# A change to a kernel

A Trainium2 kernel in raw Bass. Each change is traced through the code before it is run; then its result is given, and at the end why.

## The inputs

From the reference program:

~~~python
D_MODEL = 2048
BATCH = 1
SEQ = 256
DEPTH = 1
GRID_W = 64
CTX_LEN = 256
EPS = 1e-6
RWKV_HEADS = 16
RWKV_HEAD = 64
RWKV_DIM = RWKV_HEADS * RWKV_HEAD
DECAY_LORA = 96
AAA_LORA = 96
GATE_LORA = 256
N_DIR = 2
DECAY_SCALE = math.exp(-0.5)
LNX_EPS = 64e-5
MLA_HEADS = 16
Q_LORA = 512
KV_LORA = 512
QK_NOPE = 128
QK_ROPE = 64
V_HEAD = 128
ROPE_THETA = 10000.0
ATTN_SCALE = (QK_NOPE + QK_ROPE) ** -0.5
Q_BLOCK = 128
D_FF = 5632
CONV_W = 3
N_BRANCH = 2
RWKV_IN = 3 * RWKV_DIM + N_DIR * DECAY_LORA + N_DIR * AAA_LORA + GATE_LORA
MLA_IN = Q_LORA + KV_LORA + QK_ROPE
GATE_IN = N_BRANCH * D_MODEL
D_IN = RWKV_IN + MLA_IN + GATE_IN
RWKV_SPLITS = [RWKV_DIM, 2 * RWKV_DIM, 3 * RWKV_DIM,
               3 * RWKV_DIM + N_DIR * DECAY_LORA,
               3 * RWKV_DIM + N_DIR * (DECAY_LORA + AAA_LORA)]
DEPTH_2 = 2
D_POOL = D_MODEL // 2
D_ATTN = D_MODEL // 2
D_MIX = D_POOL + D_ATTN
POOL_WINDOWS = (2, 4, 8, 16)
N_POOL_GROUPS = len(POOL_WINDOWS)
O_POOL_V = 0
def setup_inputs(seed=0):
    out = dict(first_inputs(seed))
    for name, value in second_inputs(seed + 1).items():
        if name != "x":
            out[name + "_2"] = value
    return out
def setup_inputs(seed=0):
    import zlib
    import numpy as np
    out = dict(_drawn_inputs(seed))
    spreads = {}
    factors = {'norm_mix_pre': 4.66,
     'norm_mix_post': 8.0,
     'norm_ffn_pre': 6.715,
     'norm_ffn_post': 8.0,
     'rwkv_k_k': 46.211,
     'rwkv_k_a': 6.018,
     'rwkv_lnx_w': 38.494,
     'rwkv_lnx_b': 37.079,
     'mla_q_norm': 8.0,
     'mla_kv_norm': 8.0,
     'gate_b': 8.0,
     'ffn_conv_b': 8.0,
     'norm_w_2': 4.159,
     'pool_scale_2': 6.495,
     'q_norm_w_2': 8.0,
     'k_norm_w_2': 8.0,
     'lambda_q1_2': 3.711,
     'lambda_k1_2': 23.709,
     'lambda_k2_2': 7.969,
     'subln_w_2': 42.324}
    for name, (base, spread) in spreads.items():
        noise = np.random.default_rng([zlib.crc32(name.encode()), seed]).standard_normal(out[name].shape)
        drawn = base * np.exp(spread * noise) if base else spread * noise
        out[name] = __import__('jax').numpy.asarray(drawn.astype(out[name].dtype))
    for name, factor in factors.items():
        out[name] = (out[name] * factor).astype(out[name].dtype)
    return out
~~~

## The kernel

This version passes the check below. Parts that the changes do not touch are left out, as marked.

~~~python
from contextlib import ExitStack
import numpy as np
import concourse.bass as bass
from concourse import mybir
F32 = mybir.dt.float32
F32R = mybir.dt.float32r
ACT = mybir.ActivationFunctionType
ALU = mybir.AluOpType
AX = mybir.AxisListType
P = 128
D = 2048
DC = D // P
TOK = 256
T2 = 2 * TOK
N = 512
EPS = 1e-6
RW = 1024
LORA = 96
# ... lines 19 to 29 left out
HL = 4
# ... lines 31 to 37 stand in the diff
          ("rwkv", 8, 0, 0, 0), ("gate", 8, 16, 4, 3), ("rproj", 4, 8, 4, 3), ("mproj", 4, 16, 4, 3),
          ("wout", 4, 16, 4, 3), ("ffn0", 1, 32, 8, 6), ("ffn", 10, 48, 8, 18), ("ffn1", 1, 16, 0, 12)]
# ... lines 40 to 42 left out
def _bases():
# ... lines 44 to 47 left out
        c, b, d = c + n * nc_, b + n * nb, d + n * nd
# ... lines 49 to 62 stand in the diff
       ("mu", 30), ("b_ada_2", 96), ("norm_2", 32), ("pool_scale", 16), ("qn_2", 2), ("kn_2", 2),
# ... lines 64 to 127 left out
def head_constants():
    c = np.zeros((P, HCOLS), np.float32)
    half, row = np.arange(P) // 64, np.arange(P) % 32
    for i, n in enumerate("qk"):
        c[np.arange(P), HOFF["sum_" + n] + 2 * i + half] = 1
        c[:, HOFF["spread_" + n]:HOFF["spread_" + n] + P] = row[:, None] == 2 * i + half[None, :]
    c[:, HOFF["sum_o"]] = 1
    c[:, HOFF["spread_o"]:HOFF["spread_o"] + P] = (row == 0)[:, None]
# ... lines 136 to 141 stand in the diff
    def then(self, ins):
        ins.then_inc(self.sem, 1)
        self.n += 1
        self.eng.wait_ge(self.sem, self.n)
def build(nc, A, out):
    ctx = ExitStack()
    with ctx:
# ... lines 149 to 151 left out
        def sb(name, shape, kb, dt=F32):
            return nc.alloc_sbuf_tensor_at(name, shape, dt, offset=SBUF0 + int(kb * 1024))
# ... lines 154 to 165 left out
        mod1 = sb("mod1", [P, 96, 2], 67)
        mod2 = sb("mod2", [P, 96, 2], 67.75)
        gain = sb("gain", [P, DC, 2], 68.5)
# ... lines 169 to 174 left out
        D0 = 70
# ... lines 176 to 203 left out
        pad = sb("pad", [P, 4, 2, TOK + 2], D0 + 106)
# ... lines 205 to 211 stand in the diff
        wl = sb("wl", [P, 2, T2], D0 + 64)
# ... lines 213 to 292 left out
        v2 = sb("v2", [P, 4, N], D0 + 112)
        pr = sb("pr", [P, 3, 2, T2], D0 + 120)
        red_a = [sb(f"red_a{i}", [P, HALF], D0 + 112 + 4 * i) for i in range(2)]
# ... lines 296 to 301 stand in the diff
        rope2 = sb("rope2", [P, 2, TOK], D0 + 128)
# ... lines 303 to 317 left out
        def V(name, i=0, n=1):
            return vec[:, VOFF[name] + i:VOFF[name] + i + n]
# ... lines 320 to 331 left out
        ada_in = [sem(f"ada_in{i}") for i in range(ADA_RAW)]
# ... lines 333 to 339 left out
        red_done = sem("red_done")
        cond_in = sem("cond_in")
        cond_ready = sem("cond_ready")
        cond_st = sem("cond_st")
        cond_in2 = sem("cond_in2")
        cond_in3 = sem("cond_in3")
# ... lines 346 to 373 left out
        o_saved = sem("o_saved")
# ... lines 375 to 469 left out
        cond_keep = nc.dram_tensor("cond_keep", (P, 2, D), F32, kind="Internal").ap()
# ... lines 471 to 473 left out
        def _(sp):
# ... lines 475 to 485 left out
            sp.dma_start(cT[:, :, :, :], A["cT"]).then_inc(const_in, 16)
            sp.dma_start(vec[:, :], A["vec"]).then_inc(const_in, 16)
            sp.dma_start(con[:, 0:CFIRST], A["consts"][:, 0:CFIRST]).then_inc(const_in, 16)
            def ada_group(g):
                col = (g + 4) % ADA_HEAD * N
                for kh in range(8):
# ... lines 492 to 494 left out
                    sp.dma_start(ada_head[:, kh, :, :], A["w_ada"][256 * kh:256 * kh + 256, col:col + N].rearrange("(a p) n -> p a n", p=P)).then_inc(ada_hin[kh], 16)
# ... lines 496 to 500 left out
            sp.dma_start(con[:, CFIRST:CCOLS], A["consts"][:, CFIRST:CCOLS]).then_inc(const_in, 16)
# ... lines 502 to 507 left out
            with sp.Fori(0, 4) as it:
                col = sp.snap(it * N + RW)
                seg(cols(w_in, col), C0["kv"] + it * 16, 0, 16)
            with sp.Fori(0, 2) as it:
                col = sp.snap(it * N)
# ... lines 513 to 515 left out
            with sp.Fori(0, 8) as it:
                col = sp.snap(it * N + GATE0)
                seg(cols(w_in, col), C0["gate"] + it * 16, 0, 16)
            for name, w in (("rproj", "w_rwkv_proj"), ("mproj", "w_mla_proj"), ("wout", "w_out")):
                n = 8 if name == "rproj" else 16
                with sp.Fori(0, 4) as it:
                    col = sp.snap(it * N)
# ... lines 523 to 529 left out
            with sp.Fori(0, 10) as it:
                c = C0["ffn"] + it * 48
                col, r0, r1 = sp.snap(it * N + N), sp.snap(it * N), sp.snap(it * N + 256)
# ... lines 533 to 536 left out
            for l in range(2):
                w = A["w_in_2"][l]
                def pairs(name, col0):
                    with sp.Fori(0, 2) as it:
                        col = sp.snap(it * N + col0)
# ... lines 542 to 550 left out
                with sp.Fori(0, 4) as it:
                    col = sp.snap(it * N)
# ... lines 553 to 558 left out
        def _(pool):
# ... lines 560 to 568 stand in the diff
                if not isinstance(it, int) or it > 0 or c >= ADA_RAW:
                    pool.wait_ge(ada_used, 8 * ADA_PAIR * it + c - ADA_RAW + 1 + 8 * ADA_HEAD)
                if not isinstance(it, int):
                    pool.sem_inc(pool_gate, 1)
# ... lines 573 to 588 stand in the diff
                    else:
                        pool.dma_start(rkv[p_ * 4 - 16 + m, :, TOK:T2], sh_out[:, m, 0:TOK]).then_inc(sh_st[m], 16)
                for m in range(4):
# ... lines 592 to 605 stand in the diff
                pool.dma_start(pv[:, 0:7], A["pvec"][bass.ds(r0, 1), :, :].rearrange("o p t -> p (o t)")).then_inc(rw_in, 16)
            def lora_in(f0):
                pool.dma_start(lw2[0:LORA, 0:2, :], A["w2"][:, :, bass.ds(f0, P)]).then_inc(rw_in, 16)
                pool.dma_start(lw2[0:LORA, 2:4, :], A["a2"][:, :, bass.ds(f0, P)]).then_inc(rw_in, 16)
# ... lines 610 to 617 left out
            pool.wait_ge(red_done, RED_EARLY)
            for c in range(ADA_RAW):
                ada_half("w_ada", ADA_HEAD * N, 0, 0, c)
# ... lines 621 to 648 stand in the diff
            with pool.Fori(0, 7) as it:
                pair(it, pool.snap, False)
            pair(7, int, True)
            pool.wait_ge(rw_dve, len(FIRST_DVE) + 8 * len(RW_DVE))
            pool.dma_start(pv2[:, :], A["pvec2"][8, :, :]).then_inc(rw_in2, 16)
# ... lines 654 to 658 left out
            pool.dma_start(cond_l[:, :, :], cond_keep).then_inc(cond_in2, 16)
            pool.wait_ge(ada_used, 8 * (ADA_HEAD + 8 * ADA_PAIR))
            pool.wait_ge(w_used, C0["gate"] + 8)
# ... lines 662 to 667 left out
            pool.dma_start(x1[:, :, :], A["xT"][:, :, TOK:T2]).then_inc(x1_in, 16)
# ... lines 669 to 671 left out
            pool.wait_ge(red_done, RED_LATE)
            pool.dma_start(xall[:, :, 0:TOK], A["ctx_2T"]).then_inc(crow_in, 16)
            pool.dma_start(hcon[:, :], A["hconsts"]).then_inc(hcon_in, 16)
            pool.wait_ge(hcon_in, 16)
            pool.wait_ge(crow_in, 16)
            for l in range(2):
# ... lines 678 to 684 left out
                pool.dma_start(pw[:, :, :, :], A["pool_w"][l].rearrange("g (k p) n -> p g k n", p=P)).then_inc(pw_in, 16)
                pool.wait_ge(pw_in, 16 * l + 16)
                if l == 0:
                    pool.dma_start(cond_a[:, :, :], cond_keep).then_inc(cond_in3, 16)
                    reduce_in(RED_LATE, RED_TURN, red_a)
                    pool.wait_ge(cond_in3, 16)
# ... lines 691 to 698 stand in the diff
# ... lines 699 to 705 left out
        def _(pe):
            def ada_mm(kh, src):
                for kk in range(2):
                    for nh in range(2):
                        t = 32 * (2 * kk + nh)
                        mm = pe.matmul(PS[4][t:t + 32, 0:256], sc[:, 2 * kh + kk, :], src[:, kk, nh * 256:nh * 256 + 256],
                                       start=(kh == 0), stop=(kh == 7), tile_position=(0, t))
# ... lines 713 to 719 stand in the diff
            def ada_final(g):
                pe.wait_ge(ada_out, g + 1)
                for m in range(2):
                    mm = pe.transpose(PS[4][:, 256 + m * P:256 + m * P + P], ada_sb[:, m * P:m * P + P], ident)
                mm.then_inc(ada_fin, 1)
# ... lines 725 to 760 left out
            def head_group(g):
                if g:
                    pe.wait_ge(mod_ready, g)
                for kh in range(8):
                    pe.wait_ge(ada_hin[kh], 16 * g + 16)
# ... lines 766 to 776 left out
            def shifts(k):
# ... lines 778 to 789 left out
            pe.wait_ge(mod_ready, ADA_HEAD)
# ... lines 791 to 874 left out
            def lora(m, k, slot):
# ... lines 876 to 921 left out
            for it in range(8):
# ... lines 923 to 929 left out
                def ada(j, *khs):
                    for kh in khs:
                        ada_half(it, j, kh)
# ... lines 933 to 1034 left out
                    pe.wait_ge(rw_dve, at(FIRST_DVE, "I0"))
# ... lines 1036 to 1042 stand in the diff
                turn(b_s[0], "tb0")
# ... lines 1044 to 1050 stand in the diff
                level_b(1, 2)
# ... lines 1052 to 1058 stand in the diff
                level_b(0, 3)
                def kn_ready():
# ... lines 1061 to 1067 stand in the diff
                level_xy(0, 3)
                act_at("ta1")
# ... lines 1070 to 1096 stand in the diff
                    pe.wait_ge(lora_act, 4)
                for k in range(2):
# ... lines 1099 to 1119 stand in the diff
                        for h in range(2):
                            mm = pe.matmul(PS[(7, 5)[d]][HS[h], ch(i % 2)], g1t[d][HS[h], SCAN[d][i], :], state(d, i)[HS[h], :], start=True, stop=True)
                        done(mm, f"Z{d}{i}")
# ... lines 1123 to 1131 stand in the diff
                        c = SCAN[d][i] - 4
# ... lines 1133 to 1198 left out
            for l in range(2):
# ... lines 1200 to 1231 left out
                def heads(it):
                    c, b0 = C0[f"qkv{'ab'[it]}{l}"], B0[f"qkv{'ab'[it]}{l}"]
                    def norms(k):
# ... lines 1235 to 1245 left out
                        if k in (6, 12):
                            half = k // 12
                            pe.wait_ge(at_act[l], at(AT_ACT[l], f"sq{4 * half + 3}", it))
# ... lines 1249 to 1325 left out
        def _(act):
            own = Own(act, act_own)
            def hi(c0, lcs, width=N):
                for lc in lcs:
                    c = c0 + lc
                    if lc % 2 == 0:
                        act.wait_ge(raw_in[(lc // 2) % RAW], 2 * c0 + 16 * (lc // 8 + 1))
                    if not isinstance(c, int) or c >= HL:
                        act.wait_ge(w_used, c - HL + 1)
                    act.activation(whi[:, lc % HL, 0:width], raw[:, (lc // 2) % RAW, lc % 2, 0:width], ACT.Copy).then_inc(w_hi, 1)
            def ada_take(g):
                act.wait_ge(ada_used, g * 8 + 8)
                act.activation(ada_sb[:, :], PS[4][:, 0:256], ACT.Copy).then_inc(ada_out, 1)
# ... lines 1339 to 1348 left out
            def root(n, dst, bank, width, steps=None):
                act.wait_ge(n_mm, M0[n + 1] if steps is None else M0[n] + steps)
                act.activation(dst, PS[bank][:, 0:dst.shape[-1]], ACT.Sqrt, bias=C("eps", 0, 1), scale=1.0 / width).then_inc(n_std, 1)
# ... lines 1352 to 1477 left out
            for it in range(4):
                c = C0["kv"] + it * 16
                if it == 0:
# ... lines 1481 to 1490 left out
# ... lines 1491 to 1501 stand in the diff
# ... lines 1502 to 1562 left out
            for it in range(8):
# ... lines 1564 to 1623 left out
# ... lines 1624 to 1637 stand in the diff
# ... lines 1638 to 1640 left out
            for half, dst in enumerate((g_rwkv, g_mla)):
                for it in range(4):
                    c, d0 = C0["gate"] + half * 64 + it * 16, D1["gate"] + half * 12 + it * 3
                    if half == 0 and it == 0:
                        hi(c, (3, 4, 5, 6))
                        act.wait_ge(rw_pe, at(LAST_PE, "vr", 0, 8 * len(RW_PE) + len(FIRST_PE)))
                        act.activation(yacc[:, :], PS[7][:, 0:TOK], ACT.Sqrt, bias=C("eps", 1, 2)).then_inc(rw_act, 1)
# ... lines 1648 to 1655 left out
                    for m in range(4):
                        block_done(c + 16, d0, m, 4)
                        act.activation(dst[:, bass.ds(it * 4 + m, 1), :], PS[it % 2 * 4 + m][:, 0:TOK].unsqueeze(1), ACT.Sigmoid,
                                       bias=Vd("gate_b", it * 4 + 16 * half + m)).then_inc(blk_free, 1)
# ... lines 1660 to 1671 left out
            def out_squares(g):
                act.wait_ge(blk_free, B0["wout"] + 4 * g + 4)
# ... lines 1674 to 1707 left out
            def gelu(g, c):
                hi(c, range(16 + LA, 20 + LA))
                for m in range(4):
                    act.wait_ge(cv_done, g * 4 + m + 1)
                    act.activation(ge[:, m, :], ge[:, m, :], ACT.Gelu_apprx_tanh, bias=Vd("conv_b", g * 4 + m)).then_inc(ge_done, 1)
# ... lines 1713 to 1765 left out
            for l in range(2):
# ... lines 1767 to 1789 left out
                def heads(it):
# ... lines 1791 to 1798 left out
                    for i in range(3):
# ... lines 1800 to 1803 left out
                        else:
# ... lines 1805 to 1811 stand in the diff
# ... lines 1812 to 1814 left out
# ... lines 1815 to 1822 stand in the diff
# ... lines 1823 to 1897 left out
        def _(dve):
            own = Own(dve, dve_own)
            def lo(c0, lcs, width=N):
                for lc in lcs:
                    dve.wait_ge(w_hi, c0 + lc + 1)
# ... lines 1903 to 1916 stand in the diff
                turned_ = PS[4][:, 256:512].rearrange("p (m q r) -> p q m r", q=4, r=32)
                part = lambda kk: turned_[:, 2 * kk:2 * kk + 2, :, 0:2]
                dst = mod[:, n:n + 4, :].rearrange("p (h m) j -> p h m j", m=2)
                own.then(dve.tensor_tensor(dst, part(0), V(bias, n, 4).rearrange("p (h m) -> p h m", m=2).unsqueeze(3).to_broadcast([P, 2, 2, 2]), ALU.add))
                dve.tensor_tensor(dst, dst, part(1), ALU.add).then_inc(mod_ready, 1)
# ... lines 1922 to 1925 left out
            def add_square(n, q, sq, acc):
# ... lines 1927 to 1929 left out
                dve.tensor_tensor(acc, sq[:, 0, :] if q == 1 else acc, sq[:, q % 2, :], ALU.add).then_inc(n_add, 1)
# ... lines 1931 to 2007 left out
            def query(a):
# ... lines 2009 to 2012 left out
                dve.tensor_tensor(qpad[a % 2][64:P, 1, :], ropet[64:P, 0, :], ropet[64:P, 1, :], ALU.add).then_inc(mla_dve, 1)
# ... lines 2014 to 2054 left out
            def shift(m, mu, n, dst, latents=False, src=None):
# ... lines 2056 to 2060 left out
                dve.scalar_tensor_tensor(dst, src[:, :, 1:TOK + 1], mu_keep[:, bass.ds(mu, 1)], sh_a[:, s, :], ALU.mult, ALU.add).then_inc(sh_done, 1)
                dve.wait_ge(sh_done, n[1] + 1)
            both = lambda b: b.rearrange("p (s t) -> p s t", t=TOK)
            def kv_shift(it, m):
                if m == 0:
                    dve.wait_ge(sh_free, it + 1)
                shift(m, it * 4 + 8 + m, (B0["kv"] + it * 4 + m + 1, it * 4 + m + 1), both(sh_out[:, m, :]))
            def r_shift(it, m):
                if m == 0:
                    dve.wait_ge(sh_free, it + 5)
# ... lines 2071 to 2083 stand in the diff
                c = C0["kv"] + it * 16
# ... lines 2085 to 2097 left out
                if it == 1:
# ... lines 2099 to 2110 stand in the diff
                if i % 2 == 0 and i < 8:
# ... lines 2112 to 2122 left out
            TT, TS, STT = dve.tensor_tensor, dve.tensor_scalar, dve.scalar_tensor_tensor
# ... lines 2124 to 2212 left out
            for it in range(8):
# ... lines 2214 to 2247 left out
                def state(d, i):
                    c = SCAN[d][i]
# ... lines 2250 to 2256 stand in the diff
                mask_keys(0)
# ... lines 2258 to 2272 left out
                key_unit(done, pe_at)
# ... lines 2274 to 2280 stand in the diff
                solved(1)
# ... lines 2282 to 2285 left out
                for i in range(1, 7):
# ... lines 2287 to 2289 left out
                        pe_at("al0")
# ... lines 2291 to 2297 stand in the diff
            dve.wait_ge(rw_in2, 8 * 32 + 16)
            normed(last_done, lambda n: dve.wait_ge(rw_act, at(LAST_ACT, n, 0, 8 * len(RW_ACT) + len(FIRST_ACT))), 8)
            TT, TS, STT = dve.tensor_tensor, dve.tensor_scalar, dve.scalar_tensor_tensor
# ... lines 2301 to 2312 left out
            for g in range(4):
                split_lo(y_all[:, 1:9, :], yhi, ylo, g, 2)
                lo(C0["gate"], (8 + 2 * g, 9 + 2 * g))
            lo(C0["gate"], range(16, 16 + LA))
            for it in range(1, 8):
# ... lines 2318 to 2324 stand in the diff
                for j in range(2):
# ... lines 2326 to 2354 left out
            lo(C0["wout"], (3, 4, 5))
# ... lines 2356 to 2362 stand in the diff
                TS(wo[:, 12 + m, :], PS[m][:, 0:TOK], 1.0, None, ALU.mult).then_inc(blk_free, 1)
            dve.wait_ge(blk_free, B0["wout"] + 16)
            def residual(n, dst, src, g0, post, ready):
                own.then(TT(cf[:, :], mod1[:, g0:g0 + 16, 0], V(post, 0, 16), ALU.mult))
# ... lines 2367 to 2370 left out
                for k in range(DC):
                    if k % 4 == 0:
                        own.then(TT(src[:, k:k + 4, :], src[:, k:k + 4, :], rs[:, 0:TOK].unsqueeze(1).to_broadcast([P, 4, TOK]), ALU.mult))
                    STT(dst(k), src[:, k, :], cf[:, k:k + 1], x1[:, k, :], ALU.mult, ALU.add).then_inc(x1_done, 1)
            def gains(mod, s, g, n=DC):
                own.then(STT(gain[:, :, :], mod[:, s:s + DC, :], 1.0, g.unsqueeze(2).to_broadcast([P, DC, 2]), ALU.add, ALU.mult))
            dve.wait_ge(mod_ready, ADA_HEAD + 8 * ADA_PAIR)
            residual(WO, lambda k: x1[:, k, :], wo, 32, "mix_post", lambda: dve.wait_ge(x1_in, 16))
            gains(mod1, 64, V("ffn_pre", 0, 16))
            norm_scale(X1, nrs3[:, :])
            modulated(TOK, lambda k: x1[:, k, :], nap3, nrs3, lambda k: fhi[:, k, :], lambda k: flo[:, k, :], C0["ffn0"])
            def conv(b, g, c, before_last=None):
                for m in range(4):
# ... lines 2384 to 2390 left out
                    STT(ge[:, m, :], gpad[:, m, 2:TOK + 2], w(2), ge[:, m, :], ALU.mult, ALU.add).then_inc(cv_done, 1)
# ... lines 2392 to 2399 left out
            def add_up(c0, lc0, d0, n):
                for m in range(4):
                    block_done(c0 + lc0 + 4 * n + 4, d0 + 3 * n, m, 4)
                    k = 4 * n + m
                    TT(yffn[:, k, :], yffn[:, k, :], PS[(n + 1) % 2 * 4 + m][:, 0:TOK], ALU.add).then_inc(dn_free, 1)
# ... lines 2405 to 2430 left out
            for n in range(4):
                lo(C0["ffn1"], range(4 * n + LA, 4 * n + 2 + LA))
                if n:
                    dve.wait_ge(n_sq, Q0[YF] + n)
                    own.then(TT(nsqy[:, n - 1, 0:2, :], nsqy[:, n - 1, 0:2, :], nsqy[:, n - 1, 2:4, :], ALU.add))
                    TT(nsqy[:, n - 1, 0, :], nsqy[:, n - 1, 0, :], nsqy[:, n - 1, 1, :], ALU.add).then_inc(yf_add, 1)
# ... lines 2437 to 2440 left out
            assert lo_reduced.n == RED_LATE
# ... lines 2442 to 2448 stand in the diff
                    norm_scale(X2, nrs6[:, TOK:T2], 2)
# ... lines 2450 to 2485 left out
                def pooled(it, g):
                    dve.wait_ge(pw_mm, 4 * l + it * 2 + g + 1)
                    for j in range(2):
                        k = it * 4 + g * 2 + j
                        TS(mix[:, k, t0:T2], PS[5 + j][:, 0:T], V("pool_scale", 8 * l + k), None, ALU.mult).then_inc(pm_done, 1)
# ... lines 2491 to 2498 left out
                def late(n):
# ... lines 2500 to 2511 stand in the diff
                            dve.wait_ge(at_act[l], at(AT_ACT[l], f"sq{b}", it))
                            dve.wait_ge(at_pe[l], at(AT_PE[l], f"r{b // 2}", it))
# ... lines 2514 to 2521 stand in the diff
                            pool_steps(1, i)
                        late((i + 1) * late_n[0] // 16 - i * late_n[0] // 16)
# ... lines 2524 to 2602 left out
                for i in range(16):
                    lo(C0[f"poolv{l}"] + 16, (LA + i,))
                    pool_steps(0, i)
                    if l == 0 and i == 8:
                        dve.wait_ge(cond_in3, 16)
                    if l == 0 and i >= 8:
                        late(RED_VALUES // 8)
# ... lines 2610 to 2612 left out
# ... lines 2613 to 2618 stand in the diff
                        if it == 0 and i % 2 == 0 and i < 14:
# ... lines 2620 to 2627 left out
                    for m in range(4):
                        block_done(c + 16, D1[f"out{l}"] + it * 3, m, 4)
                        n = bass.ds(it * 4 + m, 1)
                        gate = lambda j: mod2[:, bass.ds(it * 4 + 48 * l + 32 + m, 1), j:j + 1].rearrange("p a b -> p (a b)")
                        if l == 0:
                            own.then(STT(xall[:, n, 0:TOK], PS[m][:, 0:TOK].unsqueeze(1), gate(1), xall[:, n, 0:TOK], ALU.mult, ALU.add))
                        STT(xall[:, n, TOK:T2], PS[m][:, T - TOK:T].unsqueeze(1), gate(0), xall[:, n, TOK:T2], ALU.mult, ALU.add).then_inc(blk_free, 1)
# ... lines 2635 to 2642 left out
def layout(x):
# ... lines 2644 to 2662 left out
    pvec2 = np.concatenate([np.zeros_like(pvec2[:1]), pvec2], 0)
    def two(a, b):
        return np.stack([a.reshape(DC, P).T, b.reshape(DC, P).T], 2)
# ... lines 2666 to 2672 stand in the diff
    ukv = x["mla_w_ukv"][0].reshape(512, 8, 2, 2, 128).transpose(0, 1, 3, 2, 4).reshape(512, 8 * 512)
    w_in = x["w_in"][0]
    kpe = w_in[:, MLA0 + 1024:MLA0 + 1088]
    lora = lambda w: np.concatenate([w[0].transpose(1, 0, 2), np.zeros((LORA, 2, P), np.float32)], 2)
    return {"consts": constants(), "hconsts": head_constants(), "vec": vec, "pvec": pvec, "pvec2": pvec2, "cT": cT, "xT": feature_major(np.concatenate([x["ctx"][0], x["x"][0]], 0)), "ctx_2T": feature_major(x["ctx_2"][0]),
            "w_ada": x["w_ada"][0], "w_in": w_in, "w_kpe": np.ascontiguousarray(np.concatenate([kpe, kpe], 1)),
# ... lines 2679 to 2685 stand in the diff
    arrays = layout({k: np.asarray(v) for k, v in inputs.items()})
    nc = bacc.Bacc("TRN2", target_bir_lowering=False, num_devices=1)
    A = {k: nc.dram_tensor(f"in_{k}", a.shape, F32, kind="ExternalInput").ap() for k, a in arrays.items()}
# ... lines 2689 to 2692 left out
~~~

## The check

Each version is built for the chip and then run in the instruction-level simulator with its race detector on. The run must end, and the outputs must be finite and agree with the reference within bounds. A version can fail by a data race, a semaphore race, a deadlock, NaN or inf, wrong values, a read of memory that it has not written, or a refusal by the build. The simulator fills memory that was never written with NaN and refuses most reads of bytes that still belong to an earlier tile.

## Change 1, to the kernel above

~~~diff
--- before.py
+++ after.py
@@ -31,7 +31,7 @@
 LA = 3
 ADA_RAW = 2
 ADA_HEAD = 8
-ADA_PAIR = 2
+ADA_PAIR = 1
 HALF = D // 2
 PHASES = [("ckv", 1, 16, 4, 3), ("kpe", 1, 16, 1, 0), ("cq", 1, 16, 4, 3), ("mla", 8, 8, 7, 7),
           ("kv", 4, 16, 4, 3), ("r", 2, 16, 4, 3), ("lora", 1, 16, 4, 3), ("gl", 1, 16, 2, 1),
@@ -49,14 +49,16 @@
     return chunk, block, done
 C0, B0, D1 = _bases()
 RED_FIRST = 8
-RED_KV, RED_R, RED_LORA, RED_GATE, RED_MPROJ, RED_WOUT = 20, 3, 16, 7, 4, 8
+RED_KV, RED_R, RED_LORA, RED_GATE, RED_MPROJ, RED_WOUT = 16, 3, 10, 7, 4, 8
 RED_EARLY = 3 * RED_KV + 2 * RED_R + RED_LORA
 RED_PROJ = RED_EARLY + 7 * RED_GATE + 4 * RED_MPROJ
 RED_MID = RED_PROJ + 4 * RED_WOUT
-RED_ALL = 384
-RED_VALUES, RED_A, RED_B = 8, (8, 20, 10), (20, 20, 0)
-RED_TURN = RED_ALL - sum(RED_B)
+RED_OWN, RED_BOTH = 64, 64 + 320
+RED_ALL = RED_BOTH + 32
+RED_VALUES, RED_A, RED_B, RED_C = 8, (10, 20, 10), (21, 21, 0), (2, 20, 10)
+RED_TURN = RED_BOTH - sum(RED_B)
 RED_LATE = RED_TURN - sum(RED_A) - RED_VALUES
+assert RED_EARLY == RED_OWN and sum(RED_C) == RED_ALL - RED_BOTH
 RED_FFN = [(RED_LATE - RED_MID) * (i + 1) // 10 - (RED_LATE - RED_MID) * i // 10 for i in range(10)]
 VEC = [("b_ada", 96), ("mix_pre", 16), ("mix_post", 16), ("ffn_pre", 16), ("ffn_post", 16), ("gate_b", 32),
        ("conv_w0", 44), ("conv_w1", 44), ("conv_w2", 44), ("conv_b", 44), ("q_norm", 4), ("kv_norm", 4),
@@ -136,6 +138,12 @@
     return c
 def at(labels, label, it=0, base=0):
     return base + it * len(labels) + labels.index(label) + 1
+def red_tile(n):
+    if n < RED_OWN:
+        return n
+    return RED_OWN + (n - RED_OWN) // 2 if n < RED_BOTH else RED_OWN + (RED_BOTH - RED_OWN) // 2 + n - RED_BOTH
+def red_first(m):
+    return next(n for n in range(RED_ALL) if red_tile(n) == m)
 class Own:
     def __init__(self, eng, sem):
         self.eng, self.sem, self.n = eng, sem, 0
@@ -205,7 +213,7 @@
         pad_g = sb("pad_g", [P, 2, TOK + 2], D0 + 0)
         sh_a = sb("sh_a", [P, 2, TOK], D0 + 115)
         sh_out = sb("sh_out", [P, 4, T2], D0 + 117)
-        cond_e = sb("cond_e", [P, 2, D], D0 + 74)
+        cond_e = sb("cond_e", [P, 3, D], D0 + 74)
         junk_e = sb("junk_e", [P, 2, HALF], D0 + 125)
         cond_l = sb("cond_l", [P, 2, D], D0 + 121.75)
         junk_l = sb("junk_l", [P, 2, HALF], D0 + 113.75)
@@ -296,6 +304,7 @@
         red_b = [sb(f"red_b{i}", [P, HALF], D0 + 120 + 4 * i) for i in range(2)]
         cond_a = sb("cond_a", [P, 2, D], D0 + 80)
         cond_b = sb("cond_b", [P, D], D0 + 112)
+        cond_c = sb("cond_c", [P, D], D0 + 88)
         junk_1 = sb("junk_1", [P, HALF], 60.5)
         aTs = sb("aTs", [P, 2, 4, P], D0 + 132)
         sq2 = sb("sq2", [P, 4, T2], D0 + 120)
@@ -560,9 +569,9 @@
             for i in range(4):
                 pool.dma_start(xT[:, 4 * i:4 * i + 4, :], A["xT"][:, 4 * i:4 * i + 4, :]).then_inc(xT_in[i], 16)
             def reduce_in(n0, n1, bufs=red_raw):
-                for m in range(n0 // 2, n1 // 2):
+                for m in range(red_tile(n0 - 1) + 1 if n0 else 0, red_tile(n1 - 1) + 1):
                     if m >= 2:
-                        pool.wait_ge(red_done, 2 * m - 2)
+                        pool.wait_ge(red_done, red_first(m - 1))
                     pool.dma_start(bufs[m % 2][:, :], A["w_adaT"][m // 2 * P:m // 2 * P + P, m % 2 * HALF:m % 2 * HALF + HALF]).then_inc(red_in[m % 2], 16)
             def ada_half(w, col, it, j, kh):
                 c = 8 * j + kh
@@ -573,16 +582,18 @@
                 pool.dma_start(ada_raw[c % ADA_RAW][:, :, :], A[w][256 * kh:256 * kh + 256, bass.ds(col, N)].rearrange("(a p) n -> p a n", p=P)).then_inc(ada_in[c % ADA_RAW], 16)
             pool.wait_ge(mla_dve, 8 * len(MLA_DVE))
             pool.dma_start(o_keep, oT[:, :, :]).then_inc(o_saved, 16)
-            pool.dma_start(cond_e[:, :, :], A["cond"]).then_inc(cond_in, 16)
+            pool.dma_start(cond_e[:, 0:2, :], A["cond"][:, 0:2, :]).then_inc(cond_in, 16)
             pool.sem_inc(sh_free, 1)
-            reduce_in(0, 4)
-            n_red = 4
+            reduce_in(0, 2)
+            n_red = 2
+            pool.wait_ge(o_saved, 16)
+            pool.dma_start(cond_e[:, 2, :], A["cond"][:, 2, :]).then_inc(cond_in, 16)
             base = 0
             for p_, n in enumerate((RED_KV, RED_KV, RED_KV, RED_R, RED_R, RED_LORA)):
                 for m in range(4):
                     if p_:
-                        reduce_in(n_red, base + (2 * m + 1) * n // 16 + 4)
-                        n_red = base + (2 * m + 1) * n // 16 + 4
+                        reduce_in(n_red, base + (2 * m + 1) * n // 16 + 2)
+                        n_red = base + (2 * m + 1) * n // 16 + 2
                     pool.wait_ge(sh_done, p_ * 4 + m + 2)
                     if p_ < 4:
                         pool.dma_start(rkv[p_ * 4 + 8 + m, :, :], sh_out[:, m, :]).then_inc(sh_st[m], 16)
@@ -592,14 +603,13 @@
                     pool.wait_ge(sh_st[m], p_ * 16 + 16)
                 pool.sem_inc(sh_free, 1)
                 if p_ == 0:
-                    pool.wait_ge(cond_ready, 2)
-                    pool.dma_start(cond_keep, cond_e[:, :, :]).then_inc(cond_st, 16)
+                    pool.wait_ge(cond_ready, 3)
+                    pool.dma_start(cond_keep, cond_e[:, 1:3, :]).then_inc(cond_st, 16)
                 base += n
-                last = min(base + 4, RED_EARLY)
+                last = min(base + 2, RED_EARLY)
                 reduce_in(n_red, last)
                 n_red = last
             pool.wait_ge(cond_st, 16)
-            pool.wait_ge(o_saved, 16)
             pool.wait_ge(sh_done, 29)
             def keys_in(k0, r0):
                 pool.dma_start(k_t[:, :], rkv[bass.ds(k0, 1), :, :].rearrange("o p t -> p (o t)")).then_inc(rw_in, 16)
@@ -621,28 +631,20 @@
             def pair(it, snap, last):
                 f0, r0, v1 = snap(it * P), snap(it), snap(it + 17)
                 f1, r1, k1 = snap(it * P + P), snap(it + 1), snap(it + 9)
-                cols_ = [snap(it * 2 * N + ADA_HEAD * N), snap(it * 2 * N + ADA_HEAD * N + N)]
-                next_ = snap(it * 2 * N + ADA_HEAD * N + 2 * N)
+                col, next_ = snap(it * N + ADA_HEAD * N), snap(it * N + ADA_HEAD * N + N)
                 pool.wait_ge(rw_dve, it * len(RW_DVE) + len(FIRST_DVE))
                 pool.sem_inc(pool_gate, 1)
-                def group(j, *khs):
-                    for kh in khs:
-                        ada_half("w_ada", cols_[j], it, j, kh)
                 keys_in(k1, r1)
-                group(0, 2)
                 lora_in(f1)
                 pool.dma_start(pv2[:, :], A["pvec2"][bass.ds(r0, 1), :, :].rearrange("o p t -> p (o t)")).then_inc(rw_in2, 16)
-                group(0, 3)
                 receptance_in(r1)
-                group(0, 4)
                 pool.dma_start(g2s[:, :, :], A["g2"][:, bass.ds(f0, P)].rearrange("(k p) n -> p k n", p=P)).then_inc(rw_in2, 16)
-                group(0, 5, 6, 7)
-                group(1, 0, 1)
                 pool.wait_ge(rw_dve, at(RW_DVE, "bv", it, len(FIRST_DVE)))
                 pool.sem_inc(pool_gate, 1)
                 if not last:
                     values_in(v1)
-                group(1, *range(2, 8))
+                for kh in range(ADA_RAW, 8):
+                    ada_half("w_ada", col, it, 0, kh)
                 if not last:
                     for kh in range(ADA_RAW):
                         ada_half("w_ada", next_, it + 1, 0, kh)
@@ -691,8 +693,12 @@
                     pool.wait_ge(at_dve[0], len(AT_DVE[0]))
                     pool.wait_ge(red_done, RED_TURN)
                     pool.dma_start(cond_b[:, :], cond_keep[:, 0, :]).then_inc(cond_in3, 16)
-                    reduce_in(RED_TURN, RED_ALL, red_b)
+                    reduce_in(RED_TURN, RED_BOTH, red_b)
                     pool.wait_ge(cond_in3, 32)
+                else:
+                    pool.dma_start(cond_c[:, :], cond_keep[:, 0, :]).then_inc(cond_in3, 16)
+                    reduce_in(RED_BOTH, RED_ALL, red_a)
+                    pool.wait_ge(cond_in3, 48)
                 pool.wait_ge(at_dve[l], 2 * len(AT_DVE[l]))
                 if l == 0:
                     pool.dma_start(xall[:, :, :], x2_keep).then_inc(x2_in, 16)
@@ -713,7 +719,7 @@
                 mm.then_inc(ada_used, 1)
             def ada_half(it, j, kh):
                 c = 8 * j + kh
-                pe.wait_ge(ada_in[c % ADA_RAW], it * 128 + (c // ADA_RAW + 1) * 16)
+                pe.wait_ge(ada_in[c % ADA_RAW], (it * 8 * ADA_PAIR // ADA_RAW + c // ADA_RAW + 1) * 16)
                 if kh == 0:
                     pe.wait_ge(mod_ready, it * ADA_PAIR + ADA_HEAD + j)
                 ada_mm(kh, ada_raw[c % ADA_RAW])
@@ -1036,7 +1042,6 @@
                 level_b(0, 1)
                 act_at("v")
                 turn(a_s[0], "ta0")
-                ada(0, 0)
                 level_b(1, 1)
                 level_xy(0, 1)
                 act_at("ta0")
@@ -1044,7 +1049,6 @@
                 level_xy(1, 1)
                 dve_at("ar0")
                 from_keys(1)
-                ada(0, 1)
                 level_b(0, 2)
                 act_at("tb0")
                 done(pe.matmul(PS[7][:, 0:TOK], bmean, yacc[:, :], start=True, stop=True), "mn")
@@ -1052,7 +1056,6 @@
                 level_xy(0, 2)
                 dve_at("ce")
                 turn(k_s[0], "tk0")
-                ada(0, 2)
                 level_xy(1, 2)
                 act_at("tk0")
                 done(pe.matmul(PS[7][:, 0:TOK], bmean, fin[:, 1, :], start=True, stop=True), "vr")
@@ -1061,7 +1064,6 @@
                     act_at("sq")
                     dve_at("ar1")
                 key_norms(done, kn_ready)
-                ada(0, 3)
                 level_b(1, 3)
                 act_at("sd")
                 turn(a_s[1], "ta1")
@@ -1070,27 +1072,22 @@
                 turn(b_s[1], "tb1")
                 lora_rows(done, "w0", lambda: pe.wait_ge(rw_in, it * 80 + 160))
                 level_xy(1, 3)
-                ada(0, 4)
                 level_b_values(4, 0)
                 lora_rows(done, "w1", lambda: act_at("kn"))
                 level_b(1, 4)
                 lora_rows(done, "a0", lambda: act_at("w0"))
                 level_xy(0, 4)
-                ada(0, 5)
                 act_at("P10")
                 turn(k_s[1], "tk1")
                 level_xy(1, 4)
                 lora_rows(done, "a1", lambda: act_at("w1"))
-                ada(0, 6)
                 level_b_values(5, 1)
                 key_norms_out(done, act_at)
                 last_y_b()
-                ada(0, 7)
-                ada_final(it * ADA_PAIR + ADA_HEAD)
                 act_at("a1")
                 done(pe.matmul(PS[6][:, 0:TOK], bones, bonus[:, :], start=True, stop=True), "bon")
                 level_xy(1, 5)
-                ada(1, 0)
+                ada(0, 0)
                 dve_at("kk")
                 pe.wait_ge(rw_in2, it * 32 + 32)
                 if it == 0:
@@ -1099,21 +1096,21 @@
                     mm = pe.matmul(PS[5][:, 0:TOK], g2s[:, k, :], gl[:, k, :], start=(k == 0), stop=(k == 1))
                 done(mm, "g")
                 solve(0)
-                ada(1, 1)
+                ada(0, 1)
                 solve(1)
-                ada(1, 2)
+                ada(0, 2)
                 dve_at("W0")
                 act_at("WU0")
                 chunk_steps(0)
-                ada(1, 3)
+                ada(0, 3)
                 dve_at("W1")
                 act_at("WU1")
                 chunk_outputs(0)
                 done(chunk_outputs(1), "Q")
-                ada(1, 4)
+                ada(0, 4)
                 dve_at("GH0")
                 chunk_steps(1)
-                ada(1, 5)
+                ada(0, 5)
                 for i in range(1, 7):
                     for d in range(2):
                         dve_at(f"GH{d}" if i == 1 else f"Z{d}{i - 1}")
@@ -1123,9 +1120,9 @@
                     if i == 1:
                         chunk_pairs(done, 0)
                     if i in (1, 3):
-                        ada(1, 5 + (i + 1) // 2)
+                        ada(0, 5 + (i + 1) // 2)
                     if i == 6:
-                        ada_final(it * ADA_PAIR + ADA_HEAD + 1)
+                        ada_final(it + ADA_HEAD)
                 dve_at("Z16")
                 for i in range(4, 8):
                     for d in range(2):
@@ -1491,11 +1488,11 @@
                     hi(c, range(11, 16 + LA))
                 elif it == 1:
                     hi(c, range(LA, LA + 3))
-                    act.wait_ge(cond_in, 16)
-                    for j in range(2):
+                    act.wait_ge(cond_in, 32)
+                    for j in range(3):
                         act.activation(cond_e[:, j, :], cond_e[:, j, :], ACT.Silu).then_inc(cond_ready, 1)
                         hi(c, (LA + 3 + j,))
-                    hi(c, range(LA + 5, 16 + LA))
+                    hi(c, range(LA + 6, 16 + LA))
                 else:
                     hi(c, range(LA, 16 + LA))
                 for m in range(4):
@@ -1624,14 +1621,13 @@
                 decays(done, 0, dve_at)
                 values_out(1)
                 y_out(0, 5)
-                ada_take(it * ADA_PAIR + ADA_HEAD)
                 y_out(1, 5)
                 pe_at("g")
                 done(act.activation(gsb[:, :], PS[5][:, 0:TOK], ACT.Copy), "gs")
                 decays(done, 1, dve_at)
                 solved(0)
                 solved(1)
-                ada_take(it * ADA_PAIR + ADA_HEAD + 1)
+                ada_take(it + ADA_HEAD)
                 pe_at("YZ")
                 done(act.activation(yacc[:, :].rearrange("p (b e c) -> p b e c", e=2, c=CH), psum[:, 2:4, 0:P].rearrange("p e (b c) -> p b e c", c=CH), ACT.Copy), "yc")
                 dve_at("Z16")
@@ -1805,7 +1801,7 @@
                             if l:
                                 act.wait_ge(at_dve[l], at(AT_DVE[l], "z", it))
                             elif it:
-                                act.wait_ge(red_done, RED_ALL)
+                                act.wait_ge(red_done, RED_BOTH)
                             squares(range(4))
                             hi(c, range(32 + LA, 41))
                             squares((4, 5))
@@ -1815,8 +1811,8 @@
                             act.wait_ge(at_pe[l], at(AT_PE[l], "n7", it))
                             done(act.activation(rs2[:, :], PS[5][:, :], ACT.Sqrt, bias=C("eps", 0, 1), scale=1.0 / 64))
                             hi(c, range(48, 48 + LA))
-                        if l == 0 and it == 0 and i == 2:
-                            act.wait_ge(red_done, RED_TURN)
+                        if it == 0 and i == 2:
+                            act.wait_ge(red_done, (RED_TURN, RED_ALL)[l])
                         for m in range(4):
                             block_done(c + 16 * i + 16, d0 + 3 * i, m, 4)
                             ts = slice(t0 if i == 0 else 0, T2)
@@ -1903,14 +1899,15 @@
                     dve.tensor_tensor(wlo[:, lc % HL, 0:width], raw[:, (lc // 2) % RAW, lc % 2, 0:width],
                                       whi[:, lc % HL, 0:width].bitcast(F32), ALU.subtract).then_inc(w_lo, 1)
             def reduced(n, cond, junk, raw_=red_raw):
-                m, j = n // 2, n % 2
-                b, half = m // 2, slice(m % 2 * HALF, m % 2 * HALF + HALF)
+                m = red_tile(n)
+                j, b, half = n - red_first(m), m // 2 - RED_OWN // 2, slice(m % 2 * HALF, m % 2 * HALF + HALF)
+                mod, b, bias = (mod2, b, V("b_ada_2", b)) if b >= 0 else (mod1, 96 + b, V("b_ada", 96 + b))
                 dve.wait_ge(red_in[m % 2], 16 * (m // 2) + 16)
                 if n >= len(junk):
                     dve.wait_ge(red_done, n - len(junk) + 1)
-                acc = mod2[:, b, j:j + 1]
+                acc = mod[:, b, j:j + 1]
                 dve.tensor_tensor_reduce(junk[n % len(junk)], raw_[m % 2][:, :], cond[j][:, half], 1.0,
-                                         acc if m % 2 else V("b_ada_2", b), ALU.mult, ALU.add, acc).then_inc(red_done, 1)
+                                         acc if m % 2 else bias, ALU.mult, ALU.add, acc).then_inc(red_done, 1)
             both_of = lambda buf: [buf[:, 0, :], buf[:, 1, :]]
             def ada_bias(g, mod, bias, n):
                 dve.wait_ge(ada_fin, g + 1)
@@ -2071,13 +2068,13 @@
                 shift(m, it * 4 + m, (B0["r"] + it * 4 + m + 1, it * 4 + 16 + m + 1), sh_out[:, m, 0:TOK].unsqueeze(1), True)
             def lora_shift(m):
                 shift(m, 24 + m, (B0["lora"] + m + 1, 24 + m + 1), both((wl if m < 2 else al)[:, m % 2, :]))
-            def lo_reduced(c, cond, junk, n, skip=0, width=N, after=N, shifts=None):
+            def lo_reduced(c, conds, junk, n, skip=0, width=N, after=N, shifts=None):
                 for i in range(skip, 16):
                     lo(c, (LA + i,), after if LA + i >= 16 else width)
                     if shifts and i % 2 == 1 and i < 8:
                         shifts(i // 2)
                     for _ in range((i - skip + 1) * n // (16 - skip) - (i - skip) * n // (16 - skip)):
-                        reduced(lo_reduced.n, both_of(cond), both_of(junk))
+                        reduced(lo_reduced.n, conds, both_of(junk))
                         lo_reduced.n += 1
             lo_reduced.n = 0
             for it in range(4):
@@ -2099,12 +2096,12 @@
                     for i in range(4):
                         lo(c, (LA + i,))
                         kv_shift(0, i)
-                    dve.wait_ge(cond_ready, 2)
+                    dve.wait_ge(cond_ready, 1)
                 if it:
-                    lo_reduced(c, cond_e, junk_e, RED_KV, 4 if it == 1 else 0, shifts=(lambda m: kv_shift(it - 1, m)) if it > 1 else None)
+                    lo_reduced(c, [cond_e[:, 0, :]], junk_e, RED_KV, 4 if it == 1 else 0, shifts=(lambda m: kv_shift(it - 1, m)) if it > 1 else None)
             for it in range(2):
-                lo_reduced(C0["r"] + it * 16, cond_e, junk_e, RED_R, shifts=lambda m: r_shift(0, m) if it else kv_shift(3, m))
-            lo_reduced(C0["lora"], cond_e, junk_e, RED_LORA, after=256, shifts=lambda m: r_shift(1, m))
+                lo_reduced(C0["r"] + it * 16, [cond_e[:, 0, :]], junk_e, RED_R, shifts=lambda m: r_shift(0, m) if it else kv_shift(3, m))
+            lo_reduced(C0["lora"], [cond_e[:, 0, :]], junk_e, RED_LORA, after=256, shifts=lambda m: r_shift(1, m))
             c = C0["gl"]
             for i in range(16):
                 lo(c, (LA + i,), N if LA + i >= 16 else 256)
@@ -2250,7 +2247,7 @@
                     pe_at(f"Z{d}{i}")
                     done(STT(zs[d][:, i + 1, :], PS[(7, 5)[d]][:, (i % 2) * CH:(i % 2) * CH + CH], dec[d][:, c:c + 1], hd[d][:, c, :], ALU.mult, ALU.add), f"Z{d}{i}")
                 def ada(j):
-                    ada_bias(it * ADA_PAIR + ADA_HEAD + j, mod1, "b_ada", it * 8 + 4 * ADA_HEAD + 4 * j)
+                    ada_bias(it + ADA_HEAD + j, mod1, "b_ada", it * 4 + 4 * ADA_HEAD + 4 * j)
                 start_inverse(1)
                 level(0, 1)
                 level(1, 1)
@@ -2274,7 +2271,6 @@
                 level(1, 5)
                 pe_at("bon")
                 done(TT(bv[:, :], PS[6][:, 0:TOK], v_t[:, TOK:T2], ALU.mult), "bv")
-                ada(0)
                 bonus_keys(done)
                 scaled(done, 0, act_at)
                 solved(0)
@@ -2291,7 +2287,7 @@
                     else:
                         inverse_step(own.then if i < 6 else lambda ins: done(ins, "I0"), 0, i - 2)
                 scaled_r(done)
-                ada(1)
+                ada(0)
             last_done = lambda ins, label: (ins.then_inc(rw_dve, 1), dve.wait_ge(rw_dve, at(LAST_DVE, label, 0, 8 * len(RW_DVE) + len(FIRST_DVE))))
             centred(last_done, lambda n: dve.wait_ge(rw_pe, at(LAST_PE, n, 0, 8 * len(RW_PE) + len(FIRST_PE))))
             lo(C0["gate"], (3, 4, 5, 6))
@@ -2318,7 +2314,7 @@
                 if it == 1:
                     lo(C0["gate"] + 16, range(LA, LA + 5))
                     dve.wait_ge(cond_in2, 16)
-                lo_reduced(C0["gate"] + it * 16, cond_l, junk_l, RED_GATE, 5 if it == 1 else 0)
+                lo_reduced(C0["gate"] + it * 16, both_of(cond_l), junk_l, RED_GATE, 5 if it == 1 else 0)
             dve.wait_ge(blk_free, B0["rproj"])
             for it in range(4):
                 c = C0["rproj"] + it * 8
@@ -2356,7 +2352,7 @@
             split_lo(mrg, mhi, mlo, 3)
             dve.wait_ge(s_lo, ns[0])
             for it in range(4):
-                lo_reduced(C0["wout"] + it * 16, cond_l, junk_l, RED_WOUT, 0 if it else 3)
+                lo_reduced(C0["wout"] + it * 16, both_of(cond_l), junk_l, RED_WOUT, 0 if it else 3)
             assert lo_reduced.n == RED_MID
             for m in range(4):
                 dve.wait_ge(n_sq, Q0[WO] + 4 + m)
@@ -2442,7 +2438,7 @@
             dve.wait_ge(red_done, RED_LATE)
             for l in range(2):
                 if l == 1:
-                    dve.wait_ge(red_done, RED_ALL)
+                    dve.wait_ge(red_done, RED_BOTH)
                 gains(mod2, 48 * l + 16, V("norm_2", 16 * l, 16))
                 if l == 0:
                     norm_scale(X2, nrs6[:, 0:TOK])
@@ -2500,12 +2496,14 @@
                     for _ in range(n):
                         if lo_reduced.n < RED_TURN:
                             reduced(lo_reduced.n, both_of(cond_a), [junk_1[:, :]], red_a)
+                        elif lo_reduced.n < RED_BOTH:
+                            reduced(lo_reduced.n, [cond_b[:, :], cond_a[:, 1, :]], [junk_1[:, :]], red_b)
                         else:
-                            reduced(lo_reduced.n, [cond_b[:, :], cond_a[:, 1, :]], [junk_1[:, :]], red_b)
+                            reduced(lo_reduced.n, [cond_c[:, :]], [junk_1[:, :]], red_a)
                         lo_reduced.n += 1
                 def heads(it):
                     c = C0[f"qkv{'ab'[it]}{l}"]
-                    late_n = (RED_A, RED_B)[it] if l == 0 else (0, 0, 0)
+                    late_n = (RED_A, RED_B)[it] if l == 0 else (RED_C, (0, 0, 0))[it]
                     def ropes(bs):
                         for b in bs:
                             g = V("qn_2" if b < 4 else "kn_2", l)
@@ -2514,8 +2512,8 @@
                             own.then(STT(rope2[:, 0, :], qk[:, b, TOK:T2], g, cos, ALU.mult, ALU.mult))
                             own.then(TT(rope2[:, 1, :], PS[(4, 6, 7, 4)[b // 2]][:, b % 2 * TOK:b % 2 * TOK + TOK], sin, ALU.mult))
                             done(TT(qk[:, b, TOK:T2], rope2[:, 0, :], rope2[:, 1, :], ALU.add), f"t{b}", it)
-                    if l == 0 and it:
-                        dve.wait_ge(cond_in3, 32)
+                    if l != it:
+                        dve.wait_ge(cond_in3, 32 + 16 * l)
                     for i in range(16):
                         lo(c, (LA + i,))
                         if it == 0:
@@ -2613,6 +2611,8 @@
                 heads(1)
                 gates("attng", 1)
                 dve.wait_ge(sg_done, 16 * l + 16)
+                if l:
+                    dve.wait_ge(red_done, RED_ALL)
                 def out_add(it, ahead):
                     c = C0[f"out{l}"] + it * 16
                     for i in range(13 + ahead):
@@ -2666,7 +2666,7 @@
     def feature_major(a):
         return np.ascontiguousarray(a.T.reshape(DC, P, -1).transpose(1, 0, 2))
     cT = np.ascontiguousarray(np.stack([two(x["c"], x["c_ctx"]), two(x["c_2"], x["c_ctx_2"])], 1))
-    cond = np.tile(np.stack([x["c_2"].reshape(D), x["c_ctx_2"].reshape(D)])[None], (P, 1, 1))
+    cond = np.tile(np.stack([x["c"].reshape(D), x["c_2"].reshape(D), x["c_ctx_2"].reshape(D)])[None], (P, 1, 1))
     w_ada_2 = np.concatenate(list(x["w_ada_2"]), 1)
     uq = x["mla_w_uq"][0].reshape(512, 8, 2, 192)
     uq = np.concatenate([uq[..., :128].reshape(512, 8, 256), uq[..., 128:].reshape(512, 8, 128)], 2).reshape(512, 8 * 384)
@@ -2679,7 +2679,7 @@
             "w_uq": np.ascontiguousarray(uq), "w_ukv": np.ascontiguousarray(ukv), "w2": lora(x["rwkv_w2"]), "a2": lora(x["rwkv_a2"]),
             "g2": x["rwkv_g2"][0], "w_rwkv_proj": x["w_rwkv_proj"][0], "w_mla_proj": x["w_mla_proj"][0], "w_out": x["w_out"][0],
             "w_gate": x["ffn_w_gate"][0], "w_val": x["ffn_w_val"][0], "w_down": x["ffn_w_down"][0],
-            "w_adaT": np.ascontiguousarray(w_ada_2.T), "cond": cond, "w_in_2": x["w_in_2"], "pool_w": x["pool_w_2"], "w_out_2": x["w_out_2"]}
+            "w_adaT": np.ascontiguousarray(np.concatenate([x["w_ada"][0][:, 16 * N:], w_ada_2], 1).T), "cond": cond, "w_in_2": x["w_in_2"], "pool_w": x["pool_w_2"], "w_out_2": x["w_out_2"]}
 def kernel(**inputs):
     import concourse.bacc as bacc
     from concourse.bass_utils import run_bass_kernel_spmd
~~~

### Trace

1. The diff in order.
- Constants: ADA_PAIR 2→1, new RED_* counts, RED_OWN=64, RED_BOTH=384, RED_ALL=416, RED_C.
- `red_tile`/`red_first` map value n to a w_adaT tile.
- `cond_e` grows from 2 to 3 slots (D0+74 to D0+98); `cond_c` is new at D0+88.
- Pool: `reduce_in` bounds and wait, a split `cond_in` load, an earlier `o_saved` wait, `cond_ready` 3, one ada group per pair, and a third late reduction phase.
- PE, ACT and DVE: one ada group per iteration in PS[4], three Silus, and `reduced` choosing mod1 or mod2 with one or two columns.
- ACT/DVE waits move to RED_BOTH and RED_ALL. The host stacks c, c_2, c_ctx_2 and prefixes w_adaT with w_ada columns from 16N.

2. Do the columns cover w_ada? The head makes groups 0..7, and the pair makes `it * N + ADA_HEAD * N`, groups 8..15, mod1 blocks 32..63. The rest is 4096 columns, 32 blocks of two halves, 64 tiles. For m<64, b = m//2-32 is -32..-1, so `96 + b` gives 64..95. Sums: 3·16+2·3+10 = 64, equal to RED_OWN; sum(RED_C)=32. RED_TURN=342, RED_LATE=294, RED_MID=161. The assertions hold.

3. Ada semaphores. PE waits `(it*8*1//2 + c//2 + 1)*16`: it=0,c=0 → 16; it=0,c=7 → 64; it=7,c=7 → 512. Pool issues four loads per parity per iteration, so the counts match. Pool's reuse wait at it=0,c=2 is 2-2+1+64 = 65, which is the first `ada_used` of the pair stage. `mod_ready` at it=7 asks for 15, and DVE has posted 8+7. `ada_take(it+8)` waits 8·(it+8)+8, posted by ada(0,7) at i=3, before "YZ". No cycle appears.

4. Can pool and DVE starve each other on reduction tiles? Tile m waits `red_first(m-1)`, the count at which tile m-2 is fully consumed. At p_=0, `reduce_in(2,18)` loads tile 17 after red_done≥16, and DVE it=1 makes 16. At p_=1,m=0 the bound is 19; tile 18 waits for 17. Shift 0 at it=2 occurs at i=1, after 16+1 values, so 17 is reached. Shift m+1 needs 16+2m+3 values, and the bound supplied is exactly that. At p_=5 the bounds reach 60, then 64. This progresses. While pool waits for cond_ready 3, DVE has tiles 0 and 1 and can issue lo through i=6; ACT's third Silu needs only hi(LA+4). That also progresses.

5. `cond_in` takes two DMAs, 32 in all, and ACT waits for 32, so both have fully landed. The third slot is written after `o_saved`≥16, hence after the o_keep read. DVE waits cond_ready≥1 and reads only slot 0, which Silu 0 wrote.

6. What orders the accumulator? `reduced` writes `acc = mod[:, b, j:j + 1]` and for odd m uses `acc if m % 2 else bias` as the initial value. In the old order, n=0 (m=0,j=0), n=1 (m=0,j=1), n=2 (m=1,j=0): n=2 reads the column that n=0 wrote. `dve.wait_ge(red_done, n - len(junk) + 1)` with two junk halves is red_done≥1, covering n=0.
New order in the first 64 values: red_tile(n)=n and j=0. Value 0 writes mod1[:,64,0]; value 1 reads it as initial. The condition `if n >= len(junk)` is 1≥2, false, so no red_done wait is emitted. For n=3, the wait is red_done≥2, which covers values 0 and 1. Value 2 wrote mod1[:,65,0], and value 3 reads and rewrites that same column.

7. Does something else close it? For n=3 the other wait is red_in[1]≥32. Tile 3's load waits `red_first(2)`=2, so it too covers only values 0 and 1. Could an `lo` stand between? At it=1, skip=4, n=16: i=4 gives 1, i=5 gives 16·2//12=2, i=6 gives 16·3//12=4. So i=6 issues values 2 and 3 back to back, with no `lo` between. Shifts are None at it=1. The call passes `both_of(junk)`, so len(junk) is 2.

8. Is program order on VectorE enough? The Trainium skill's VectorE page says the DRAIN does not make a same-engine read-after-write safe: a `[P,1]` statistic used by the next op as a scalar was read stale without a semaphore. That is this shape, and the pair is also a write-after-write on one column. The kernel uses `own.then` elsewhere for such chains. The edge from 2 to 3 is missing on every schedule, and likewise for every odd n up to 63.

9. Late phase: RED_C passes `[junk_1[:, :]]`, one junk, so the wait is red_done≥n and the chain is ordered. For n from 64 to 383, two columns alternate: value 66 reads value 64's column under red_done≥65, which is ordered.

10. Mod1's second column: `gains(mod1, 64, ...)` reads `mod[:, s:s + DC, :]`, both columns of blocks 64..79. The reductions fill only j=0, and the ada groups stop at block 63. No printed line writes mod1[:,64:80,1], so this is a read of unwritten bytes in the FFN phase. Any initialising memset would be in omitted lines. It comes far later than step 6.

11. `cond_c` at D0+88 covers D0+88..96, the second slot of `cond_a` (D0+80..96). Its load is in the l=1 branch, and pool has by then waited for at_dve[0] through 2·len(AT_DVE[0]), whose tracked order with the last l=0 reductions lies in omitted lines.

12. Ranking: the unordered accumulator chain is met first, in the kv phase at it=1, and follows from printed lines. The unwritten mod1 column would be second, as an uninitialised read. The expected report is a data race on mod1 between consecutive DVE tensor_tensor_reduce instructions.

Verdict before the run: it fails with a data race (chance of passing: 3 in 100).

### Result

The version failed with a data race.

~~~text
RaceCondition: Single-core race (core 0)
READ(mod1_61) without proper synchronization with prior op WRITE(mod1_61) which is DVE instruction #418, but this READ is only synchronized with DVE instructions through #416.
Prior Instruction I-40931 : DVE TENSOR_TENSOR_REDUCE wait:S[red_in0]>=16 out=[dt.float32@junk_e_107_set:[[2048, 128], [1, 1024]], dt.float32@mod1_61_set+128:[[192, 128], [1, 1]]] in=[dt.float32@red_raw0_54_set:[[1024, 128], [1, 1024]], dt.float32@cond_e_106_set:[[6144, 128], [1, 1024]], dt.float32@vec_60_set+64:[[564, 128], [1, 1]], 1] isa_opcode=174 verify=True op_name=TENSOR_TENSOR_REDUCE rd1_en=True subdim=0 shape=CustomDveShape.TTSS imm2=0.0 row=1 perf_max=0 stateful=False 
Current Instruction I-40935 : DVE TENSOR_TENSOR_REDUCE wait:S[red_in1]>=16 out=[dt.float32@junk_e_107_set+1024:[[2048, 128], [1, 1024]], dt.float32@mod1_61_set+128:[[192, 128], [1, 1]]] in=[dt.float32@red_raw1_55_set:[[1024, 128], [1, 1024]], dt.float32@cond_e_106_set+1024:[[6144, 128], [1, 1024]], dt.float32@mod1_61_set+128:[[192, 128], [1, 1]], 1] isa_opcode=174 verify=True op_name=TENSOR_TENSOR_REDUCE rd1_en=True subdim=0 shape=CustomDveShape.TTSS imm2=0.0 row=1 perf_max=0 stateful=False 
~~~

## Trying a fix

Steps 6 to 8 found it: DVE #418 is value 2, the message's WRITE of `mod1_61` at +128; value 3, current, READs it, synchronized only through #416. `reduced` needs a column wait. Step 10's likely unwritten column is mended in `gains`, since only column 0 is reduced.

~~~diff
--- before.py
+++ after.py
@@ -1904,6 +1904,7 @@
                 mod, b, bias = (mod2, b, V("b_ada_2", b)) if b >= 0 else (mod1, 96 + b, V("b_ada", 96 + b))
                 dve.wait_ge(red_in[m % 2], 16 * (m // 2) + 16)
-                if n >= len(junk):
-                    dve.wait_ge(red_done, n - len(junk) + 1)
+                need = max(n - len(junk), red_first(m - 1) + j if m % 2 else -1) + 1
+                if need > 0:
+                    dve.wait_ge(red_done, need)
                 acc = mod[:, b, j:j + 1]
                 dve.tensor_tensor_reduce(junk[n % len(junk)], raw_[m % 2][:, :], cond[j][:, half], 1.0,
@@ -2369,9 +2370,9 @@
                         own.then(TT(src[:, k:k + 4, :], src[:, k:k + 4, :], rs[:, 0:TOK].unsqueeze(1).to_broadcast([P, 4, TOK]), ALU.mult))
                     STT(dst(k), src[:, k, :], cf[:, k:k + 1], x1[:, k, :], ALU.mult, ALU.add).then_inc(x1_done, 1)
-            def gains(mod, s, g, n=DC):
-                own.then(STT(gain[:, :, :], mod[:, s:s + DC, :], 1.0, g.unsqueeze(2).to_broadcast([P, DC, 2]), ALU.add, ALU.mult))
+            def gains(mod, s, g, n=DC, w=2):
+                own.then(STT(gain[:, :, 0:w], mod[:, s:s + DC, 0:w], 1.0, g.unsqueeze(2).to_broadcast([P, DC, w]), ALU.add, ALU.mult))
             dve.wait_ge(mod_ready, ADA_HEAD + 8 * ADA_PAIR)
             residual(WO, lambda k: x1[:, k, :], wo, 32, "mix_post", lambda: dve.wait_ge(x1_in, 16))
-            gains(mod1, 64, V("ffn_pre", 0, 16))
+            gains(mod1, 64, V("ffn_pre", 0, 16), w=1)
             norm_scale(X1, nrs3[:, :])
             modulated(TOK, lambda k: x1[:, k, :], nap3, nrs3, lambda k: fhi[:, k, :], lambda k: flo[:, k, :], C0["ffn0"])
~~~

An odd tile now waits for the even tile's value on its column: count n below 64, n - 1 between 64 and 383. Earlier DVE instructions post these counts, so no cycle arises. The FFN gain reads only reduced column 0. Remaining risks are left-out code that needs a fresh second gain column, and the space and order of `cond_e`, `cond_c` and `red_a` in layer 1. These are moderate, so passing is likelier than not. Chance of passing: 75 in 100.

The patched version passed the check.

The run confirms the simulator's check, not a chip, where it was not run. The wait cures the race. The sentence before the patch that says "#418 is value 2" is false: `mod1_61_set+128` behind `red_in0`>=16 is value 0, and the current instruction is value 1. The `gains` hunk guesses at left-out lines; no run tested it alone, and it gives up refreshing the second gain column.

## Why change 1 failed

The message reports a same-engine read with no synchronization behind the write. The Trainium skill's VectorE page gives the rule behind it: the DRAIN does not make a same-engine read-after-write safe. Before the change two columns alternated, so value 2 read value 0's column behind `red_done`>=1, and the junk wait also protected the accumulator. After it, value 1 reads value 0's column, and with two junk halves no `red_done` wait is emitted for value 1.

On a chip (not run), an `lo` stands between values 0 and 1, and one intervening op removed staleness in the measurements. Values 2 and 3 are issued back to back, the shape measured stale for a [P,1] scalar operand, so harm is likely there.

The trace in hindsight. The forecast was right, and step 6 decided it. Step 8 is false in "likewise for every odd n up to 63": in the second and third reduction passes `shifts` runs just before values 17, 19, 21, 23 and 33, 35, 37, 39, and in the r and lora passes it also runs between values 48 and 49, 50 and 51, 54 and 55, and 56 and 57. Its `dve.wait_ge(sh_done, n[1] + 1)` waits on a DVE op issued after the preceding value, and VectorE's queue is strict FIFO.

Step 10's second fault was reached by no run of the version without the mend. The patched version takes that read away, since `w=1` leaves the FFN gain reading column 0 alone. Steps 10 and 11 leaned on left-out lines; step 11's `cond_c` overlap is unchanged in the patched version, which passed the simulator.

To carry over. When a change shortens the distance between two VectorE instructions that use one accumulator column, recompute each wait that was sized for the scratch buffers against that new distance. Also check which columns of the result still have a writer before a later whole-tile read.
